# A change to a kernel

A Trainium2 kernel in raw Bass. Each change is traced through the code before it is run; then its result is given, and at the end why.

## The inputs

From the reference program:

~~~python
D_MODEL = 1024
BATCH = 1
SEQ = 128
DEPTH = 2
DEC_BATCH = 1
DEC_SEQ = 512
PAST_LEN = 128
GRID_W = 64
ROPE_THETA = 10000.0
Q_BLOCK = 128
EPS = 1e-6
D_MIX = D_MODEL
GROUP_W = D_MIX // 4
RW_HEADS = 4
RW_HEAD_DIM = GROUP_W // RW_HEADS
RW_DECAY_RANK = 64
RW_ICLR_RANK = 32
RW_GATE_RANK = 128
RW_DECAY_SCALE = 0.6065306597
MLA_HEADS = 4
MLA_NOPE_DIM = 64
MLA_ROPE_DIM = 32
MLA_V_DIM = GROUP_W // MLA_HEADS
MLA_QK_DIM = MLA_NOPE_DIM + MLA_ROPE_DIM
MLA_Q_RANK = 192
MLA_KV_RANK = 128
GQA_HEADS = 4
GQA_KV_HEADS = 2
GQA_HEAD_DIM = GROUP_W // GQA_HEADS
GQA_GROUP = GQA_HEADS // GQA_KV_HEADS
CONV_W = 3
IN_SPLITS = (
    GROUP_W, GROUP_W, GROUP_W,
    RW_DECAY_RANK, RW_DECAY_RANK,
    RW_ICLR_RANK, RW_ICLR_RANK,
    RW_GATE_RANK,
    MLA_Q_RANK, MLA_KV_RANK, MLA_ROPE_DIM,
    GQA_HEADS * GQA_HEAD_DIM, GQA_KV_HEADS * GQA_HEAD_DIM, GQA_KV_HEADS * GQA_HEAD_DIM,
    GROUP_W, GROUP_W, GROUP_W,
)
D_IN = 2720
PEER_HEADS = 8
PEER_N_KEYS = 128
~~~

The reference program's inputs, by name, type and shape:

~~~text
x_prompt: float32 [1, 128, 1024]
x_sample: float32 [1, 512, 1024]
state_rwkv: float32 [1, 2, 2, 4, 64, 64]
cache_mla_ckv: float32 [1, 2, 128, 128]
cache_mla_krope: float32 [1, 2, 128, 32]
cache_gqa_k: float32 [1, 2, 128, 2, 64]
cache_gqa_v: float32 [1, 2, 128, 2, 64]
c: float32 [1, 1024]
c_ctx: float32 [1024]
norm1_g: float32 [2, 1024]
norm2_g: float32 [2, 1024]
w_mod: float32 [2, 1024, 6144]
b_mod: float32 [2, 6144]
w_in: float32 [2, 1024, 2720]
w_out: float32 [2, 1024, 1024]
rw_w0: float32 [2, 2, 256]
rw_wu: float32 [2, 2, 64, 256]
rw_a0: float32 [2, 2, 256]
rw_au: float32 [2, 2, 32, 256]
rw_gu: float32 [2, 128, 256]
rw_kk: float32 [2, 256]
rw_ka: float32 [2, 256]
rw_rk: float32 [2, 4, 64]
rw_gn: float32 [2, 256]
mla_qa_g: float32 [2, 192]
mla_wuq: float32 [2, 192, 384]
mla_kva_g: float32 [2, 128]
mla_wukv: float32 [2, 128, 512]
mla_qn_g: float32 [2, 96]
mla_kn_g: float32 [2, 96]
gqa_qn_g: float32 [2, 64]
gqa_kn_g: float32 [2, 64]
conv_w: float32 [2, 3, 256]
conv_b: float32 [2, 256]
peer_wq: float32 [2, 1024, 2048]
peer_k1: float32 [2, 8, 128, 128]
peer_k2: float32 [2, 8, 128, 128]
peer_u: float32 [2, 16384, 1024]
peer_v: float32 [2, 16384, 1024]
~~~

## The kernel

This version passes the check below. Parts that the changes do not touch are left out, as marked.

~~~python
from contextlib import ExitStack, contextmanager
import numpy as np
import concourse.bass as bass
from concourse import mybir
F32 = mybir.dt.float32
U32 = mybir.dt.uint32
ALU = mybir.AluOpType
ACT = mybir.ActivationFunctionType
AX = mybir.AxisListType
P = 128
DEPTH, D, SEQ, DEC, PAST = 2, 1024, 128, 512, 128
TILES = (SEQ + DEC) // P
# ... lines 13 to 18 left out
DECAY = 0.6065306597
Q_RANK, KV_RANK, ROPE, NOPE = 192, 128, 32, 64
QK = NOPE + ROPE
# ... lines 22 to 28 stand in the diff
ZX, ZB, ZC = 1952, 2208, 2464
ROW_PARTS = [("rw_kk", 256), ("rw_ka", 256), ("wa0", 1024), ("rw_rk", 256), ("rw_gn", 256),
             ("qa_g", 192), ("kva_g", 128), ("qk_g", 768), ("gqa_g", 384),
# ... lines 32 to 45 left out
def constants():
# ... lines 47 to 52 left out
    before = [s < t, s > t]
    for d in range(2):
        put(f"tri{d}", np.concatenate([before[d], before[d] | (s == t)], 1))
        levels = []
        for j in range(7):
            w = 2 ** j
            first, second = (s, t) if d == 0 else (t, s)
            levels.append((s // (2 * w) == t // (2 * w)) & (first // w % 2 == 0) & (second // w % 2 == 1))
        put(f"level{d}", np.concatenate(levels, 1))
        early = (s < 64) if d == 0 else (s >= 64)
        put(f"cum{d}", (before[d] | (s == t)).astype(np.float32) - early)
# ... lines 64 to 66 left out
    pos = np.arange(DEC)
    row, col = (pos // 64).astype(np.float32), (pos % 64).astype(np.float32)
# ... lines 69 to 85 left out
class Order:
    def __init__(self, eng, sem, base=0):
        self.eng, self.sem, self.base, self.n = eng, sem, base, 0
# ... lines 89 to 91 left out
    def mark(self, ins):
        ins.then_inc(self.sem, 1)
        self.n += 1
# ... lines 95 to 98 left out
def stage(nc):
    with ExitStack() as ctx:
        made = []
        def sem(name):
            made.append(ctx.enter_context(nc.semaphore(name, num=FIRST_STAGE_SEMAPHORE + len(made))))
# ... lines 104 to 110 left out
        self.inp, self.out = {}, {}
# ... lines 112 to 127 left out
def stage_begin(nc, m):
    CHUNKS, NB = 4, -(-D_IN // 512)
# ... lines 130 to 139 left out
    with stage(nc) as sem:
# ... lines 141 to 159 left out
        with nc.Block() as block:
            @block.sync
            def _(eng):
# ... lines 163 to 166 left out
                def load_piece(i):
# ... lines 168 to 170 left out
                    eng.dma_start(m.mod_piece[i % BUFFERS], m.inp["w_mod"][l, c * P:(c + 1) * P, part * D:(part + 1) * D]).then_inc(
                        piece_loaded[i % BUFFERS], 16)
                def load_bias(q):
# ... lines 174 to 176 left out
                    eng.dma_start(m.mod_bias[0:1, :], m.inp["b_mod"][l, part * D:(part + 1) * D].unsqueeze(0)).then_inc(bias_loaded, 16)
# ... lines 178 to 188 left out
                eng.dma_start(m.cond[:, :, :], m.inp["cond"]).then_inc(cond_loaded, 16)
                load_chunk(0)
                eng.dma_start(m.const[:, 0:P], m.inp["const"][:, 0:P]).then_inc(ident_loaded, 16)
                for l in range(DEPTH):
                    eng.dma_start(m.norm_g[:, l, :, :], m.inp["norm_g"][l]).then_inc(params_loaded, 16)
                eng.dma_start(m.chunk_bias, m.inp["b_mod"][0, 0:CHUNKS * 512].partition_broadcast(2)).then_inc(params_loaded, 16)
                load_chunk(1)
                eng.dma_start(m.x[:, 0, :], m.inp["x_prompt"][0]).then_inc(x_loaded[0], 16)
                eng.dma_start(m.x[:, 1:TILES, :], m.inp["x_sample"][0].rearrange("(t p) d -> p t d", p=P)).then_inc(x_loaded[1], 16)
# ... lines 198 to 201 left out
                for i in range(NP * KC):
# ... lines 203 to 207 left out
                    if i == 20:
                        eng.dma_start(m.rows[:, :], m.inp["rows"][0].partition_broadcast(P)).then_inc(rows_loaded, 16)
# ... lines 210 to 214 left out
                eng.dma_start(m.const[:, P:], m.inp["const"][:, P:]).then_inc(const_loaded, 16)
# ... lines 216 to 218 left out
            def _(eng):
# ... lines 220 to 226 left out
            def _(eng):
# ... lines 228 to 251 left out
                    eng.activation(m.z[:, t, n * 512:n * 512 + cols], m.ps[:, 4 + i % 4, 0:cols], ACT.Copy).then_inc(kept.sem, kept.one("block", i))
# ... lines 253 to 260 left out
            def _(eng):
# ... lines 262 to 321 left out
                    mm.then_inc(made.sem, made.one("block", i))
# ... lines 323 to 327 left out
            def _(eng):
# ... lines 329 to 354 left out
                def keep_part(q):
# ... lines 356 to 359 left out
                    if v % 2 == 1:
                        col(ins)
                        scale = m.mod_col[l][:, v, :, :]
                        ins = eng.scalar_tensor_tensor(scale, scale, 1.0, bc(m.norm_g[:, l, v // 2, :], 1, 2), ALU.add, ALU.mult)
# ... lines 364 to 392 left out
def stage_norm_project(nc, m, l):
    NB = -(-D_IN // 512)
    XS = m.o
    with stage(nc) as sem:
# ... lines 397 to 410 left out
        with nc.Block() as block:
            @block.sync
            def _(eng):
                src = at_layer(m.inp["w_in"], l).rearrange("(c p) n -> p c n", p=P)
                for n in range(NB):
# ... lines 416 to 419 left out
                    if n == 1:
                        eng.dma_start(m.rows[:, :], m.inp["rows"][l].partition_broadcast(P)).then_inc(rows_loaded, 16)
                        eng.dma_start(m.const[:, P:], m.inp["const"][:, P:]).then_inc(rows_loaded, 16)
                eng.wait_ge(rows_loaded, 32)
            @block.scalar
            def _(eng):
# ... lines 426 to 435 left out
                        kept[1].sem, kept[1].one("block", i // 2))
            @block.gpsimd
            def _(eng):
# ... lines 439 to 442 left out
            def _(eng):
# ... lines 444 to 456 left out
                        kept[0].sem, kept[0].one("block", i // 2))
            @block.tensor
            def _(eng):
# ... lines 460 to 478 left out
                    mm.then_inc(made.sem, made.one("block", i))
def stage_rwkv(nc, m, l):
# ... lines 481 to 495 left out
    with stage(nc) as sem:
        loaded, gate_loaded = sem("rwkv_weights_loaded"), sem("gate_weights_loaded")
# ... lines 498 to 503 left out
        squares = [Marks(sem(f"squares{d}"), "sum") for d in LANES]
# ... lines 505 to 510 left out
        with nc.Block() as block:
            @block.sync
            def _(eng):
                eng.dma_start(m.wu[:, :, :], at_layer(m.inp["rw_wu"], l).rearrange("e r n -> r e n")).then_inc(loaded, 16)
                eng.dma_start(m.au[:, :, :], at_layer(m.inp["rw_au"], l).rearrange("e r n -> r e n")).then_inc(loaded, 16)
                eng.dma_start(m.gu[:, :], at_layer(m.inp["rw_gu"], l)).then_inc(gate_loaded, 16)
                for d in LANES:
# ... lines 518 to 522 left out
                    for par in range(2):
                        eng.dma_start(m.state[d][par * HD:(par + 1) * HD, :, par * HD:(par + 1) * HD],
                                      m.inp["state"][bass.ds(l, 1), d, par].rearrange("l k q v -> (l k) q v")).then_inc(state_loaded[d], 16)
# ... lines 526 to 529 left out
            def _(eng):
                def prepare(part, d, n):
# ... lines 532 to 538 left out
                    elif part == 2:
                        eng.wait_ge(*act[d]("rank_copied", n))
                        if n == 0:
                            eng.wait_ge(loaded, 32)
# ... lines 543 to 658 left out
            def _(eng):
# ... lines 660 to 698 left out
            def _(eng):
                def norm(d, n):
                    eng.wait_ge(*squares[d]("sum", n))
# ... lines 702 to 724 left out
            def _(eng):
# ... lines 726 to 730 left out
                def prepare(part, d, n):
# ... lines 732 to 734 left out
                    if part == 1:
# ... lines 736 to 738 left out
                        eng.tensor_scalar(m.kn[d][:, 0:4], m.kn[d][:, 0:4], EPS, None, ALU.add).then_inc(squares[d].sem, squares[d].one("sum", n))
# ... lines 740 to 751 left out
                    elif part == 4:
                        eng.wait_ge(*act[d]("decays_read", n))
                        eng.tensor_tensor(m.dec[d][:, 3, :], bank(d, 0)[:, 0:GW], m.sg[d][:, 0:GW], ALU.subtract).then_inc(
# ... lines 755 to 796 left out
                def keep(d, n):
                    eng.wait_ge(*pe[d]("end", n))
                    eng.tensor_copy(m.o[:, tile_of(n, d), d * GW:(d + 1) * GW], bank(d, 2)[:, 0:GW]).then_inc(vec[d].sem, vec[d].one("y_kept", n))
                    for q in range(2):
                        ins = eng.scalar_tensor_tensor(m.state[d][:, q, :], bank(d, 3)[:, q * P:(q + 1) * P],
# ... lines 802 to 827 left out
def stage_mix(nc, m, l):
    STEPS = TILES + 1
    with stage(nc) as sem:
        loaded, kept_out, stored = sem("attn_loaded"), sem("caches_kept_out"), sem("caches_stored")
# ... lines 832 to 843 left out
        u_ready, shifted, conv_ordered = sem("conv_u_ready"), sem("conv_u_shifted"), sem("conv_order")
        ident = const(m, "ident")
        def slot(i):
# ... lines 847 to 849 left out
        with nc.Block() as block:
            @block.sync
            def _(eng):
                wuq = at_layer(m.inp["mla_wuq"], l)
                eng.dma_start(m.wuq0, wuq[0:P, :]).then_inc(loaded, 16)
                eng.dma_start(m.wuq1, wuq[P:Q_RANK, :]).then_inc(loaded, 16)
                eng.dma_start(m.wukv, at_layer(m.inp["mla_wukv"], l)).then_inc(loaded, 16)
                eng.dma_start(m.cache_ckv, at_layer(m.inp["cache_mla_ckv"][0], l)).then_inc(loaded, 16)
                eng.dma_start(m.cache_krope, at_layer(m.inp["cache_mla_krope"][0], l)).then_inc(loaded, 16)
                eng.dma_start(m.cache_k, at_layer(m.inp["cache_gqa_k"][0], l).rearrange("t h x -> t (h x)")).then_inc(loaded, 16)
                eng.dma_start(m.cache_v, at_layer(m.inp["cache_gqa_v"][0], l).rearrange("t h x -> t (h x)")).then_inc(loaded, 16)
# ... lines 861 to 866 left out
                u, before, after = m.conv_u, m.conv_before, m.conv_after
                for a, b in ((0, 112), (112, P - 1)):
                    eng.dma_start(before[a + 1:b + 1, :, :], u[a:b, :, :]).then_inc(shifted, 16)
                    eng.dma_start(after[a:b, :, :], u[a + 1:b + 1, :, :]).then_inc(shifted, 16)
                eng.dma_start(before[0:1, 2:TILES, :], u[P - 1:P, 1:TILES - 1, :]).then_inc(shifted, 16)
                eng.dma_start(after[P - 1:P, 1:TILES - 1, :], u[0:1, 2:TILES, :]).then_inc(shifted, 16)
                eng.wait_ge(stored, 32)
                eng.wait_ge(kept_out, 32)
                eng.wait_ge(loaded, 112)
                eng.wait_ge(shifted, 96)
            @block.scalar
            def _(eng):
# ... lines 879 to 914 left out
                def keep_turned(i):
# ... lines 916 to 920 left out
                    eng.activation(m.kTg[:, slot(i) * P:(slot(i) + 1) * P], m.ps[:, 1, 2 * P:3 * P], ACT.Copy).then_inc(
                        turned_kept.sem, turned_kept.one("tile", i))
                def keep_expanded(i):
# ... lines 924 to 927 left out
                    if i == TILES:
                        eng.wait_ge(loaded, 112)
# ... lines 930 to 935 left out
                    eng.activation(m.vm[:, slot(i), :].rearrange("p (h x) -> p h x", h=4), kv[:, :, NOPE:P], ACT.Copy).then_inc(
# ... lines 937 to 979 left out
            def _(eng):
# ... lines 981 to 1007 left out
            def _(eng):
# ... lines 1009 to 1045 left out
                eng.wait_ge(loaded, 112)
# ... lines 1047 to 1060 left out
            def _(eng):
# ... lines 1062 to 1144 left out
def stage_attention(nc, m, l):
# ... lines 1146 to 1156 left out
    with stage(nc) as sem:
# ... lines 1158 to 1164 left out
        with nc.Block() as block:
            @block.sync
            def _(eng):
# ... lines 1168 to 1176 left out
            def _(eng):
                conv = Order(eng, conv_ordered)
                for t in range(TILES):
                    before, after, u = m.conv_before[:, t, :], m.conv_after[:, t, :], m.conv_u[:, t, :]
# ... lines 1181 to 1187 left out
            def _(eng):
# ... lines 1189 to 1228 left out
            def _(eng):
# ... lines 1230 to 1248 left out
            def _(eng):
# ... lines 1250 to 1284 left out
def top16_step(eng, k, values, index, src, scratch):
    if k == 0:
        return eng.max(values[:, 0:8], src)
    if k == 1:
        return eng.max_index(index[:, 0:8], values[:, 0:8], src)
    if k == 2:
        return eng.match_replace(scratch, values[:, 0:8], src, -3e38)
    if k == 3:
        return eng.max(values[:, 8:16], scratch)
    return eng.max_index(index[:, 8:16], values[:, 8:16], scratch)
STORED_BLOCK = 3
KEY_STEPS, PAIR_STEPS = 5, 14
HEAD_PAIR_STEPS = KEY_STEPS + 1 + PAIR_STEPS
SHARE_STEPS = 4
RANK_STEPS = HEADS // 2 * HEAD_PAIR_STEPS + SHARE_STEPS
FETCHED, DENSE = (0, 1, 2), (3, 4)
RANK_ORDER = (0, 3, 4, 1, 2)
ND = len(DENSE)
NT = ND * P
D0 = DENSE[0] * P
CHUNK, SUB = 32, 4
CHUNKS, SUBS = NT // CHUNK, P // SUB
GROUP = 8
TABLE_U, TABLE_V = 4, 3
def rank_step(eng, m, o, sems, pos, i):
# ... lines 1310 to 1319 stand in the diff
            o.mark(eng.tensor_reduce(sums, m.shifted, AX.X, ALU.add))
        elif k == 2:
            o.mark(eng.reciprocal(inverses, sums))
        else:
            share = m.dense_share if dense else m.share
            ins = eng.tensor_tensor(share.rearrange("p (h k) -> p h k", h=HEADS), m.shifted, bc(inverses, 2, TOPK), ALU.mult)
            if dense:
                ins.then_inc(sems.dense_ranked, 1)
            else:
                o.mark(ins)
        return
    if k < KEY_STEPS:
        if k == 0:
            if pos == 0:
                eng.wait_ge(*sems.first_scores("heads", h // 2))
            elif h // 2 == STORED_BLOCK:
                eng.wait_ge(sems.scores_loaded, 16 * pos)
        for c in range(4):
            a = 2 * h + c
            src = m.score_tile[:, a, :] if pos == 0 or h // 2 == STORED_BLOCK else m.score_kept[h // 2][:, t - 1, c, :]
            o.mark(top16_step(eng, k, m.key_v[:, a, :], m.key_i[:, a, :], src, m.scratch[:, c * P:(c + 1) * P]))
        return
    k -= KEY_STEPS
    if k == 0:
        if h == HEADS - 2:
            eng.sem_inc(sems.keys_ranked, 1)
        o.mark(eng.tensor_copy(m.key_f[:, 2 * h:2 * h + 4, :], m.key_i[:, 2 * h:2 * h + 4, :]))
# ... lines 1347 to 1350 left out
    if k == 0:
        for c in range(2):
            o.mark(eng.tensor_tensor(m.cand[:, c, :].rearrange("p (a b) -> p a b", a=TOPK), bc(by_head[:, c, 0, :], 2, TOPK),
# ... lines 1354 to 1360 stand in the diff
        o.mark(eng.tensor_scalar(m.digit_i[:, :, 1, :], m.pos[:, h:h + 2, :], 15, None, ALU.bitwise_and))
    elif k == 8:
        o.mark(eng.tensor_copy(m.digit_f, m.digit_i.rearrange("p c d k -> p (c d) k")))
    elif k == 9:
        o.mark(eng.tensor_tensor(m.onehot, bc(m.digit_f, 3, TOPK), bc(bc(const(m, "iota", 0, TOPK), 1, TOPK), 1, 4), ALU.is_equal))
    elif k == 10:
        o.mark(eng.tensor_tensor(m.onehot, m.onehot, bc(m.key_f[:, 2 * h:2 * h + 4, :], 2, TOPK), ALU.mult))
    elif k == 11:
        o.mark(eng.tensor_reduce(m.number, m.onehot, AX.X, ALU.add))
    elif k == 12 and dense:
        if h == 0 and DENSE.index(t) > 0:
            eng.wait_ge(*sems.unit_made("unit", turn_unit(DENSE.index(t) - 1)))
        o.mark(eng.tensor_copy(m.dense_key.rearrange("p d (h k) -> p h d k", h=HEADS)[:, h:h + 2, :, :], number))
    elif k == 12:
        o.mark(eng.scalar_tensor_tensor(number[:, :, 0, :], number[:, :, 0, :], float(NKEY), number[:, :, 1, :], ALU.mult, ALU.add))
    elif not dense:
# ... lines 1377 to 1394 stand in the diff
        self.scores_loaded, self.keys_ranked = sem("next_scores_loaded"), sem("keys_ranked")
# ... lines 1396 to 1408 stand in the diff
    WQ_ORDER = (2, 3, 0, 1)
    ADD_BEFORE = {2: 2, 7: 3, 12: 4, 17: 5, 22: 6, 26: 7, 28: 8, 30: 9}
    RSTD_BEFORE = {9: 1, 19: 2, 27: 3, 31: 4}
# ... lines 1412 to 1418 stand in the diff
        w_out_loaded = sem("w_out_loaded")
        o_first_turned, o_first_kept_a, o_first_kept_v = Marks(sem("o_first_turned"), "half"), sem("o_first_kept_scalar"), sem("o_first_kept_vector")
# ... lines 1421 to 1427 left out
        first_q, first_q_kept = Marks(sem("first_queries_made"), "block"), Marks(sem("first_queries_kept"), "block")
# ... lines 1429 to 1432 left out
        used_v, used_t = sem("rows_used_by_vector"), sem("rows_used_by_tensor")
# ... lines 1434 to 1437 left out
        unit_made, unit_kept = sems.unit_made, Marks(sem("unit_kept"), "unit")
# ... lines 1439 to 1442 left out
        def place_of(j):
            r, use, _ = ring_place(j)
            per_layer = sum(ring_place(i)[0] == r for i in range(NROWS))
            return m.ring[r], m.row_loaded[r], 16 * (l * per_layer + use + 1)
        def row_here(eng, j):
            slot, loaded, value = place_of(j)
            eng.wait_ge(loaded, value)
            return slot
        def gate_part(b):
            return m.gate_group[b // GROUP % 2].rearrange("p (c i t) -> p c i t", i=GROUP, t=CHUNK)[:, :, b % GROUP, :]
        with nc.Block() as block:
            @block.sync
            def _(eng):
                w_out = at_layer(m.inp["w_out"], l).rearrange("(c p) n -> p c n", p=P)
                src = at_layer(m.inp["peer_wq"], l).rearrange("(c p) n -> p c n", p=P)
                eng.dma_start(m.we[1], w_out[:, :, 512:1024]).then_inc(w_out_loaded, 16)
                eng.dma_start(m.wq_first[0], src[:, :, 0:512]).then_inc(wq_first_loaded[0], 16)
                eng.dma_start(m.keys, at_layer(m.inp["keys"], l)).then_inc(keys_loaded, 16)
# ... lines 1461 to 1464 left out
                for p, n in enumerate(WQ_ORDER):
# ... lines 1466 to 1473 left out
                def load_scores(pos):
                    eng.wait_ge(sems.keys_ranked, pos)
                    eng.dma_start(m.score_tile[:, PER * STORED_BLOCK:PER * (STORED_BLOCK + 1), :], m.scores[RANK_ORDER[pos] - 1]).then_inc(
                        sems.scores_loaded, 16)
# ... lines 1478 to 1487 left out
                def load_u(b):
                    if b >= TABLE_U:
                        eng.wait_ge(*unit_made("unit", block_unit(b - TABLE_U)))
                    eng.dma_start(m.table_u[b % TABLE_U], m.inp["peer_ut"][l, b]).then_inc(u_loaded[b % TABLE_U], 16)
                def load_v(b):
                    if b >= TABLE_V:
                        eng.wait_ge(v_used, b - TABLE_V + 1)
                    eng.dma_start(m.table_v[b % TABLE_V], m.inp["peer_v"][l, b * P:(b + 1) * P, :]).then_inc(v_loaded[b % TABLE_V], 16)
# ... lines 1496 to 1504 left out
                eng.wait_ge(*unit_made("unit", build_unit(ND - 1, SUBS - 1)))
# ... lines 1506 to 1511 left out
                late_scores = sum(block_behind(b) < 76 for b in range(NKEY))
# ... lines 1513 to 1521 left out
                if l + 1 == DEPTH:
                    for n, t in enumerate(FETCHED + DENSE):
# ... lines 1524 to 1528 left out
            def _(eng):
                SLOT_OF_WQ = 4
                def add_output(i):
                    t, n = i // 2, i % 2
                    x = m.x[:, t, n * 512:(n + 1) * 512]
                    eng.wait_ge(*out_gated("block", i))
                    eng.tensor_tensor(x, x, m.out_tmp[i % 2], ALU.add).then_inc(out_added.sem, out_added.one("block", i))
                def rstd(t):
                    eng.wait_ge(*squares("tile", t))
                    eng.tensor_scalar(m.small[:, 8 + t:9 + t], m.small[:, t:t + 1], EPS, None, ALU.add).then_inc(
                        eps_added.sem, eps_added.one("tile", t))
                    eng.wait_ge(*eps_added("tile", t))
                    eng.tensor_tensor(m.small[:, 16 + t:17 + t], m.small[:, 8 + t:9 + t], m.neg_half[:, 0:1], ALU.pow).then_inc(
                        rstd_ready.sem, rstd_ready.one("tile", t))
# ... lines 1543 to 1571 stand in the diff
                    eng.wait_ge(*out_added("block", 2 * t + 1))
                    if t >= 2:
                        eng.wait_ge(*tile_turned("tile", t - 2))
# ... lines 1575 to 1587 left out
                def keep_first(n):
                    eng.wait_ge(*first_q("block", n))
                    if n > 0:
                        eng.wait_ge(*first_s("block", n - 1))
                    eng.activation(m.q_first, m.ps[:, 6, :], ACT.Copy).then_inc(first_q_kept.sem, first_q_kept.one("block", n))
                    eng.wait_ge(*first_s("block", n))
                    eng.activation(m.score_tile[:, PER * n:PER * (n + 1), :].rearrange("p j n -> p (j n)"), m.ps[:, 7, :],
                                   ACT.Copy).then_inc(sems.first_scores.sem, sems.first_scores.one("heads", n))
# ... lines 1596 to 1627 left out
                    keep_rest_s(PER * (n + 1) - 1)
                def exp_best(pos):
                    eng.wait_ge(sems.best_shifted, pos + 1)
# ... lines 1631 to 1637 stand in the diff
                    eng.wait_ge(*unit_made("unit", u))
                    at = slice(d * P, (d + 1) * P)
                    eng.activation(m.slot_rows[:, 0:2, at], m.ps[:, 6 + u % 2, 0:2 * P].rearrange("p (k x) -> p k x", k=2), ACT.Copy)
# ... lines 1641 to 1644 left out
                def first_onehot(d, b):
                    n = SUBS * d + b
                    if n >= 2:
                        eng.wait_ge(*unit_made("unit", build_unit((n - 2) // SUBS, (n - 2) % SUBS)))
# ... lines 1649 to 1660 left out
                def keep_build(d, b):
                    u, c = build_unit(d, b), (d * P + b * SUB) // CHUNK
                    eng.wait_ge(*unit_made("unit", u))
                    if b * SUB % CHUNK == 0 and c >= 2:
                        eng.wait_ge(gates_stored[c % 2], 16 * (c // 2))
                    to = m.gate_chunk[c % 2].rearrange("p (i t) -> p t i", t=CHUNK)[:, b * SUB % CHUNK:b * SUB % CHUNK + SUB, :]
                    eng.activation(to, m.ps[:, 6 + u % 2, :].rearrange("p (t i) -> p t i", t=SUB), ACT.Copy).then_inc(
                        unit_kept.sem, unit_kept.one("unit", u))
                    if b % 2 == 0 and b + 2 < SUBS:
                        first_onehot(d, b + 2)
                def keep_rows(t, b):
# ... lines 1672 to 1678 stand in the diff
                    u = block_unit(b)
                    if b == 0:
                        for stored in gates_stored:
# ... lines 1682 to 1684 left out
                        eng.wait_ge(v_used, b - 1)
                    eng.activation(m.dense_acts[b % 2], m.ps[:, 6 + u % 2, 0:NT], ACT.Gelu_apprx_tanh).then_inc(
# ... lines 1687 to 1692 stand in the diff
                        gelu(0, 1)
                    if k == HALF:
                        eng.wait_ge(weights_ready, 2)
# ... lines 1696 to 1714 stand in the diff
                        exp_best(3)
                    if k == SLOTS + SHARES_BEHIND[4]:
                        exp_best(4)
                    if k == LATE_TURN:
                        keep_rows(2, 0)
                        keep_rows(2, 1)
                    for b in BLOCK_BEHIND[k]:
                        keep_block(b)
                    if k % (2 * SLOTS) == SLOTS - 1:
                        gelu(1 + k // (2 * SLOTS), 1)
            @block.tensor
            def _(eng):
# ... lines 1727 to 1731 left out
                def rest_queries(j):
# ... lines 1733 to 1735 left out
                    if j == 1:
                        eng.wait_ge(*sems.first_scores("heads", NB - 1))
# ... lines 1738 to 1764 left out
                    mm.then_inc(out_made.sem, out_made.one("block", i))
# ... lines 1766 to 1777 left out
                def first(n):
# ... lines 1779 to 1791 left out
                    mm.then_inc(first_q.sem, first_q.one("block", n))
# ... lines 1793 to 1797 left out
                    else:
                        eng.wait_ge(*sems.first_scores("heads", n - 1))
# ... lines 1800 to 1802 left out
                    mm.then_inc(first_s.sem, first_s.one("block", n))
# ... lines 1804 to 1847 left out
                def turn_keys(d):
                    u = turn_unit(d)
                    to = bank_free(u)
                    eng.wait_ge(sems.dense_ranked, d + 1)
# ... lines 1852 to 1854 left out
                def build_gates(d, b):
                    u, n = build_unit(d, b), SUBS * d + b
# ... lines 1857 to 1865 left out
                def turn_rows(t, b):
                    u = row_unit(t, b)
                    to = bank_free(u)
                    for c in range(4):
                        mm = eng.transpose(to[:, c * P:(c + 1) * P], m.hT[:, 4 * b + c, t * P:(t + 1) * P], ident)
                    mm.then_inc(unit_made.sem, unit_made.one("unit", u))
# ... lines 1872 to 1878 left out
                def dense_sums(b):
                    eng.wait_ge(acts_ready, b + 1)
                    eng.wait_ge(v_loaded[b % TABLE_V], 16 * (b // TABLE_V + 1))
                    if b == 0:
                        eng.wait_ge(used_v, SLOTS)
                    for d in range(ND):
                        for n in range(2):
                            mm = eng.matmul(m.ps[:, 2 * d + n, :], m.dense_acts[b % 2][:, d * P:(d + 1) * P], m.table_v[b % TABLE_V][:, n * 512:(n + 1) * 512],
# ... lines 1887 to 1905 stand in the diff
                for b in range(NKEY):
                    if b == BLOCKS_BEFORE_TURN:
                        turn_rows(2, 0)
                        turn_rows(2, 1)
# ... lines 1910 to 1914 left out
            def _(eng):
# ... lines 1916 to 1923 left out
                                      ALU.mult).then_inc(out_gated.sem, out_gated.one("block", i))
# ... lines 1925 to 1938 left out
                                            m.mod_col[l][:, 3, 0, c:c + 1], m.mod_col[l][:, 2, 0, c:c + 1], ALU.mult, ALU.add)
                ins.then_inc(h_first, 1)
# ... lines 1941 to 1947 stand in the diff
                        else:
                            eng.wait_ge(*unit_kept("unit", row_unit(i, 1)))
                    row_j = row_here(eng, j)
                    eng.tensor_tensor_reduce(row_j, row_j, h_first_rows if i == 0 else m.h_row, 1.0, 0.0, ALU.mult, ALU.add,
                                             m.acts[:, k:k + 1]).then_inc(used_v, 1)
                def half(ap, h):
                    return ap[:, h * HALF:(h + 1) * HALF]
                def weigh(i, h):
                    if i > 0:
                        eng.wait_ge(used_t, SLOTS)
                    o.after(0)
                    eng.wait_ge(gelu_ready, 2 * i + h + 1)
# ... lines 1960 to 1966 stand in the diff
                    else:
                        eng.wait_ge(used_v, rows_used(j)[0] - 1)
                        ins = eng.scalar_tensor_tensor(m.row_sum, row_j, m.weight[:, k:k + 1], m.row_sum, ALU.mult, ALU.add)
                    ins.then_inc(used_v, 1)
                def residual(t, total):
                    res(eng.tensor_tensor(m.sum, total, m.gate[:, 1, min(t, 1), :], ALU.mult))
                    res(eng.tensor_tensor(m.x[:, t, :], m.x[:, t, :], m.sum, ALU.add))
                def sum_in_banks(b):
                    return m.ps[:, b:b + 2, :].rearrange("p b n -> p (b n)")
                def onehots(d, b):
                    n, at = SUBS * d + b, d * P + b * SUB
                    if n >= 2:
                        eng.wait_ge(*unit_made("unit", build_unit((n - 2) // SUBS, (n - 2) % SUBS)))
# ... lines 1980 to 1986 stand in the diff
                                                    m.slot_rows[:, 2, at + i:at + i + 1], ALU.is_equal, ALU.mult)
                        ins.then_inc(first_by_vector, 1)
                    eng.tensor_tensor(m.second_onehot[n % 2], bc(const(m, "iota"), 1, SUB), bc(m.slot_rows[:, 1, at:at + SUB], 2, NKEY),
                                      ALU.is_equal).then_inc(second_ready, 1)
# ... lines 1991 to 1996 left out
                def rank(pos, first, last):
                    for i in range(first, last):
                        rank_step(eng, m, o, sems, pos, i)
                SPREAD = 2 * TOPK
                GATE_BEHIND = {1: 3, 6: 4, 11: 5, 17: 6, 20: 7, 22: 8, 24: 9}
                def spread_steps(k):
                    i = HEAD_PAIR_STEPS * (1 + k // SPREAD) + k % SPREAD
                    return k >= SPREAD and k % SPREAD < HEAD_PAIR_STEPS and i < RANK_STEPS - SHARE_STEPS, i
                rank(0, 0, HEAD_PAIR_STEPS)
                gate_output(2)
                for k in range(SLOTS):
                    dot(0, k)
                    if k in GATE_BEHIND:
                        gate_output(GATE_BEHIND[k])
                    if 18 <= k < 28:
                        rank(0, HEAD_PAIR_STEPS + 2 * (k - 18), HEAD_PAIR_STEPS + 2 * (k - 17))
                    due, i = spread_steps(k)
                    if due:
# ... lines 2015 to 2040 stand in the diff
                        weigh(1, 0)
                    for b in BLOCK_BEHIND[k]:
                        dense_block(b)
                for k in range(SLOTS):
# ... lines 2045 to 2047 left out
                    if 8 <= k < 8 + RANK_STEPS - SHARE_STEPS:
                        rank(4, k - 8, k - 7)
                    elif 0 <= k - SHARES_BEHIND[4] < SHARE_STEPS:
# ... lines 2051 to 2057 stand in the diff
                    if k == 104:
                        weigh(2, 0)
                    for b in BLOCK_BEHIND[2 * SLOTS + k]:
                        dense_block(b)
                for k in range(SLOTS):
# ... lines 2063 to 2065 left out
                    for b in BLOCK_BEHIND[3 * SLOTS + k]:
                        dense_block(b)
                eng.wait_ge(used_v, rows_used(NROWS - 1)[0])
                residual(2, m.row_sum)
                eng.wait_ge(v_used, NKEY)
                for d, t in enumerate(DENSE):
                    residual(t, sum_in_banks(2 * d))
def at_layer_rows(table):
    return table.rearrange("l e d -> (l e) d")
def place(nc, ctx, m):
    def sb(name, shape, dt=F32):
        return ctx.enter_context(nc.sbuf_tensor(name, shape, dt))
    m.x = sb("x", [P, TILES, D])
    m.o = sb("o", [P, TILES, D])
    m.hT = sb("hT", [P, KC, TOK])
    m.z = sb("z", [P, TILES, D_IN])
    m.rows = sb("rows", [P, NROW])
    m.const = sb("const", [P, NCONST])
    m.gate = sb("gate", [P, 2, 2, D])
    mod_col = sb("mod_col", [P, DEPTH, 4, 2, KC])
    m.mod_col = [mod_col[:, l, :, :, :] for l in range(DEPTH)]
    m.norm_g = sb("norm_g", [P, DEPTH, 2, KC])
    m.cond = sb("cond", [P, KC, 2])
    m.small = sb("small", [P, 32])
    m.neg_half = sb("neg_half", [P, 16])
    wall = sb("w", [P, 2 * KC * 512])
# ... lines 2092 to 2101 left out
    m.latT = sb("latT", [P, 384])
    m.cond_tanh = m.latT[:, 256:256 + 2 * KC].rearrange("p (c s) -> p c s", c=KC)
    m.state = [sb(f"state{d}", [P, 2, P]) for d in range(2)]
    m.state_in = [sb(f"state_in{d}", [P, 2, P]) for d in range(2)]
    m.gu = sb("gu", [P, GW])
    hall = m.hT[:, :, :].rearrange("p c n -> p (c n)")
    lane = []
    for d, (region, at) in enumerate(((wall, 0), (hall, 0))):
        lane.append(region[:, at:at + 5120])
# ... lines 2111 to 2115 left out
    for d in range(2):
# ... lines 2117 to 2132 left out
        m.bd.append(b[:, 768:1024])
        m.kk.append(b[:, 1024:1280])
        m.tmp.append(b[:, 1280:1536])
        m.kn.append(sb(f"kn{d}", [P, 8]))
        m.ends.append(sb(f"ends{d}", [P, 4]))
        m.wdT.append(m.o[0:64, d, 512:640])
        m.adT.append(m.o[0:32, d, 640:768])
# ... lines 2140 to 2166 left out
    m.keys = wall[:, 0:2048].rearrange("p (j n) -> p j n", j=2 * HEADS)
# ... lines 2168 to 2171 left out
    m.key_v = oall[:, 0:256].rearrange("p (j n) -> p j n", j=2 * HEADS)
    m.key_f = oall[:, 256:512].rearrange("p (j n) -> p j n", j=2 * HEADS)
    m.scratch = oall[:, 512:1024]
    m.cand = oall[:, 1024:1536].rearrange("p (c n) -> p c n", c=2)
    m.onehot = oall[:, 1536:2560].rearrange("p (d k j) -> p d k j", d=4, k=TOPK)
    m.best = oall[:, 2560:2688].rearrange("p (h n) -> p h n", h=HEADS)
    m.shifted = oall[:, 2688:2816].rearrange("p (h n) -> p h n", h=HEADS)
# ... lines 2179 to 2181 left out
    ints = sb("ints", [P, 512], U32)
    m.key_i = ints[:, 0:256].rearrange("p (j n) -> p j n", j=2 * HEADS)
    m.pos = ints[:, 256:384].rearrange("p (h n) -> p h n", h=HEADS)
    m.digit_i = ints[:, 384:448].rearrange("p (c d k) -> p c d k", c=2, d=2)
    m.experts = sb("experts", [P, 2, SLOTS], U32)
    m.q_first = oall[:, 3072:3584]
    m.diag = oall[:, 3072:4096].rearrange("p (s n) -> p s n", s=DIAGS)
    m.q_rest = oall[:, 4096:5120].rearrange("p (b n) -> p b n", b=2)
    m.row_sum, m.sum, m.h_row = wall[:, 6144:7168], oall[:, 1536:2560], oall[:, 4096:5120]
# ... lines 2191 to 2196 stand in the diff
    m.gate_chunk = [wall[:, 4096:8192], zall[:, 8 * D:12 * D]]
    m.gate_group = [wall[:, 4096:4096 + GROUP * NT], m.rows[:, 2048:2048 + GROUP * NT]]
    m.dense_acts = [wall[:, 7168 + b * NT:7168 + (b + 1) * NT] for b in range(2)]
    m.table_u = [zall[:, (8 + b) * D:(9 + b) * D].rearrange("p (c n) -> p c n", c=KC) for b in range(TABLE_U)]
    m.table_v = [zall[:, 12 * D:13 * D], wall[:, 0:1024], wall[:, 1024:2048]]
    m.row_loaded = [ctx.enter_context(nc.semaphore(f"row_loaded{s}")) for s in range(RING)]
# ... lines 2203 to 2213 left out
IN = ["x_prompt", "x_sample", "cache_mla_ckv", "cache_mla_krope", "cache_gqa_k", "cache_gqa_v",
      "b_mod", "w_mod", "w_in", "w_out", "rw_wu", "rw_au", "rw_gu", "mla_wuq", "mla_wukv", "peer_wq",
      "peer_u", "peer_v"]
def layout(inputs):
# ... lines 2218 to 2230 left out
    a["rows"] = np.concatenate([parts[k] for k, _ in ROW_PARTS], 1)
    s = g["state_rwkv"][0].reshape(DEPTH, 2, 2, 2, HD, HD)
    a["state"] = np.ascontiguousarray(s.transpose(0, 1, 3, 5, 2, 4))
    keys = np.stack([g["peer_k1"], g["peer_k2"]], 2).reshape(DEPTH, 2 * HEADS, NKEY, P)
    a["keys"] = np.ascontiguousarray(keys.transpose(0, 3, 1, 2))
    a["peer_ut"] = np.ascontiguousarray(g["peer_u"].reshape(DEPTH, NKEY, NKEY, KC, P).transpose(0, 1, 4, 3, 2))
# ... lines 2237 to 2240 left out
def declare(nc, arrays):
    m = Memory()
    for name, a in arrays.items():
        m.inp[name] = nc.dram_tensor("in_" + name, a.shape, F32, kind="ExternalInput").ap()
# ... lines 2245 to 2260 left out
~~~

## The check

Each version is built for the chip and then run in the instruction-level simulator with its race detector on. The run must end, and the outputs must be finite and agree with the reference within bounds. A version can fail by a data race, a semaphore race, a deadlock, NaN or inf, wrong values, a read of memory that it has not written, or a refusal by the build. The simulator fills memory that was never written with NaN and refuses most reads of bytes that still belong to an earlier tile.

## Change 1, to the kernel above

~~~diff
--- before.py
+++ after.py
@@ -22,7 +22,7 @@
 HEADS, NKEY, TOPK, NEXP = 8, 128, 16, 128 * 128
 SLOTS = HEADS * TOPK
 RING, DIAGS = 13, 8
-LATE_RING, EARLY_ROWS = 8, 169
+LATE_RING, EARLY_ROWS = 8, 182
 FIRST_STAGE_SEMAPHORE = 160
 ZR, ZK, ZV, ZWD, ZAD, ZGD = 0, 256, 512, 768, 896, 960
 ZQC, ZCKV, ZKR, ZQG, ZKG, ZVG = 1088, 1280, 1408, 1440, 1696, 1824
@@ -1310,10 +1310,11 @@
     o.after(0)
     t, dense = RANK_ORDER[pos], RANK_ORDER[pos] in DENSE
     h, k = 2 * (i // HEAD_PAIR_STEPS), i % HEAD_PAIR_STEPS
+    best = m.best_kept if t == 1 else m.best
     if h == HEADS:
         sums, inverses = m.share_sum[:, 0:HEADS], m.share_sum[:, HEADS:2 * HEADS]
         if k == 0:
-            eng.tensor_tensor(m.shifted, m.best, m.best[:, :, 0:1].broadcast_to((P, HEADS, TOPK)), ALU.subtract).then_inc(
+            eng.tensor_tensor(m.shifted, best, best[:, :, 0:1].broadcast_to((P, HEADS, TOPK)), ALU.subtract).then_inc(
                 sems.best_shifted, 1)
         elif k == 1:
             eng.wait_ge(sems.best_exp_ready, pos + 1)
@@ -1354,7 +1355,7 @@
                                      bc(by_head[:, c, 1, :], 1, TOPK), ALU.add))
     elif k < 6:
         for c in range(2):
-            o.mark(top16_step(eng, k - 1, m.best[:, h + c, :], m.pos[:, h + c, :], m.cand[:, c, :], m.scratch[:, c * 256:(c + 1) * 256]))
+            o.mark(top16_step(eng, k - 1, best[:, h + c, :], m.pos[:, h + c, :], m.cand[:, c, :], m.scratch[:, c * 256:(c + 1) * 256]))
     elif k == 6:
         o.mark(eng.tensor_scalar(m.digit_i[:, :, 0, :], m.pos[:, h:h + 2, :], 4, None, ALU.logical_shift_right))
     elif k == 7:
@@ -1377,18 +1378,38 @@
         eng.tensor_scalar(m.experts[:, FETCHED.index(t) % 2, h * TOPK:(h + 2) * TOPK].rearrange("p (c k) -> p c k", c=2), number[:, :, 0, :],
                           row(m, "expert_base"), None, ALU.add).then_inc(sems.experts_ready, 1)
 ROW_UNITS = 2
-FIRST_ROW, LAST_ROW, LATE_TURN = 40, 508, 200
+FIRST_ROW, LAST_ROW, LATE_TURN = 57, 508, 200
+FIRST_TURN, FIRST_BUILD = 62, 64
 def block_behind(b):
     return FIRST_ROW + b * (LAST_ROW - FIRST_ROW) // NKEY
 def turn_unit(d):
-    return d * (1 + SUBS + ROW_UNITS)
+    return ROW_UNITS + d * (1 + SUBS)
 def build_unit(d, b):
     return turn_unit(d) + 1 + b
 BLOCKS_BEFORE_TURN = sum(block_behind(b) < LATE_TURN for b in range(NKEY))
 def row_unit(t, b):
-    return (1 + SUBS if t == 1 else 2 * (1 + SUBS) + ROW_UNITS + BLOCKS_BEFORE_TURN) + b
+    return (0 if t == 1 else ROW_UNITS + 2 * (1 + SUBS) + BLOCKS_BEFORE_TURN) + b
 def block_unit(b):
     return 2 * (1 + SUBS) + ROW_UNITS + b + (ROW_UNITS if b >= BLOCKS_BEFORE_TURN else 0)
+def row_requests():
+    order = [(0, 0, k) for k in range(SLOTS)]
+    mixed = 0
+    for k in range(SLOTS):
+        order.append((0, 1, k))
+        if 16 <= k < 64 and k % 3 == 0 or k >= 64 and k % 2 == 1:
+            order.append((1, 0, mixed))
+            mixed += 1
+    order += [(1, 0, k) for k in range(mixed, SLOTS)] + [(1, 1, k) for k in range(SLOTS)]
+    return order + [(2, phase, k) for phase in range(2) for k in range(SLOTS)]
+REQUESTS = row_requests()
+REQUEST_OF = {r: j for j, r in enumerate(REQUESTS)}
+def by_tensor(j):
+    return REQUESTS[j][:2] == (0, 1)
+def ring_place(j):
+    if j < EARLY_ROWS:
+        return j % RING, j // RING, j - RING if j >= RING else None
+    i = j - EARLY_ROWS
+    return i % LATE_RING, EARLY_ROWS // RING + i // LATE_RING, j - LATE_RING if i >= LATE_RING else EARLY_ROWS - RING + i
 class RankSemaphores:
     def __init__(self, sem):
         self.first_scores = Marks(sem("first_scores_kept"), "heads")
@@ -1396,13 +1417,8 @@
         self.experts_ready, self.best_shifted, self.best_exp_ready = sem("experts_ready"), sem("best_shifted"), sem("best_exp_ready")
         self.dense_ranked, self.unit_made = sem("dense_tile_ranked"), Marks(sem("unit_made"), "unit")
 def rows_used(j):
-    by_t = min(max(j + 1 - SLOTS, 0), SLOTS)
+    by_t = sum(by_tensor(i) for i in range(j + 1))
     return j + 1 - by_t, by_t
-def ring_place(j):
-    if j < EARLY_ROWS:
-        return j % RING, j // RING, j - RING if j >= RING else None
-    i = j - EARLY_ROWS
-    return i % LATE_RING, EARLY_ROWS // RING + i // LATE_RING, j - LATE_RING if i >= LATE_RING else EARLY_ROWS - RING + i
 def stage_experts(nc, m, l):
     NB, PER = 4, 4
     OUTS = 2 * TILES
@@ -1412,7 +1428,7 @@
     NROWS = len(FETCHED) * 2 * SLOTS
     HALF, LATE_HALF = SLOTS // 2, 6
     SHARES_BEHIND = {3: 96, 4: 88}
-    EARLY_BUILD = {54 + 2 * b: b for b in range(SUBS)}
+    EARLY_BUILD = {FIRST_BUILD + 2 * b: b for b in range(SUBS)}
     BLOCK_BEHIND = {r: [b for b in range(NKEY) if block_behind(b) == r] for r in range(4 * SLOTS)}
     with stage(nc) as sem:
         sems = RankSemaphores(sem)
@@ -1543,29 +1559,26 @@
                 add_output(0)
                 add_output(1)
                 rstd(0)
-                for i in range(len(FETCHED)):
-                    for phase, table in enumerate((m.inp["peer_u"], m.inp["peer_v"])):
-                        for k in range(SLOTS):
-                            j = (2 * i + phase) * SLOTS + k
-                            if phase == 0 and k % (2 * TOPK) == 0:
-                                eng.wait_ge(sems.experts_ready, HEADS // 2 * i + k // (2 * TOPK) + 1)
-                            if j in ADD_BEFORE:
-                                add_output(ADD_BEFORE[j])
-                            if j in RSTD_BEFORE:
-                                rstd(RSTD_BEFORE[j])
-                            if j == SLOT_OF_WQ:
-                                eng.wait_ge(*first_q("block", 1))
-                            before = ring_place(j)[2]
-                            if before is not None:
-                                by_v, by_t = rows_used(before)
-                                old_phase = before // SLOTS
-                                if old_phase == 1:
-                                    eng.wait_ge(used_t, by_t)
-                                else:
-                                    eng.wait_ge(used_v, by_v)
-                            slot, loaded, _ = place_of(j)
-                            eng.indirect_dma_start(slot, None, at_layer_rows(table),
-                                                   bass.IndirectOffsetOnAxis(ap=m.experts[:, i % 2, k:k + 1], axis=0)).then_inc(loaded, 16)
+                for j, (i, phase, k) in enumerate(REQUESTS):
+                    table = m.inp["peer_v"] if phase else m.inp["peer_u"]
+                    if phase == 0 and k % (2 * TOPK) == 0:
+                        eng.wait_ge(sems.experts_ready, HEADS // 2 * i + k // (2 * TOPK) + 1)
+                    if j in ADD_BEFORE:
+                        add_output(ADD_BEFORE[j])
+                    if j in RSTD_BEFORE:
+                        rstd(RSTD_BEFORE[j])
+                    if j == SLOT_OF_WQ:
+                        eng.wait_ge(*first_q("block", 1))
+                    before = ring_place(j)[2]
+                    if before is not None:
+                        by_v, by_t = rows_used(before)
+                        if by_tensor(before):
+                            eng.wait_ge(used_t, by_t)
+                        else:
+                            eng.wait_ge(used_v, by_v)
+                    slot, loaded, _ = place_of(j)
+                    eng.indirect_dma_start(slot, None, at_layer_rows(table),
+                                           bass.IndirectOffsetOnAxis(ap=m.experts[:, i % 2, k:k + 1], axis=0)).then_inc(loaded, 16)
             @block.scalar
             def _(eng):
                 def square(t):
@@ -1631,7 +1644,7 @@
                     eng.activation(m.shifted, m.shifted, ACT.Exp).then_inc(sems.best_exp_ready, 1)
                 def gelu(i, h):
                     at = slice(h * HALF, (h + 1) * HALF)
-                    eng.wait_ge(used_v, rows_used(2 * i * SLOTS + (h + 1) * HALF - 1)[0])
+                    eng.wait_ge(used_v, rows_used(REQUEST_OF[i, 0, (h + 1) * HALF - 1])[0])
                     eng.activation(m.cube[:, at], m.acts[:, at], ACT.Gelu_apprx_tanh).then_inc(gelu_ready, 1)
                 def keep_turned(d):
                     u = turn_unit(d)
@@ -1672,7 +1685,7 @@
                     u = row_unit(t, b)
                     eng.wait_ge(*unit_made("unit", u))
                     if t > 1:
-                        eng.wait_ge(used_v, rows_used(2 * SLOTS * (t - 1) + SLOTS - 1)[0])
+                        eng.wait_ge(used_v, rows_used(REQUEST_OF[t - 1, 0, SLOTS - 1])[0])
                     eng.activation(m.h_row[:, b * 512:(b + 1) * 512], m.ps[:, 6 + u % 2, :], ACT.Copy).then_inc(
                         unit_kept.sem, unit_kept.one("unit", u))
                 def keep_block(b):
@@ -1687,6 +1700,8 @@
                         unit_kept.sem, unit_kept.one("unit", u))
                 exp_best(0)
                 gelu(0, 0)
+                keep_rows(1, 0)
+                keep_rows(1, 1)
                 eng.wait_ge(weights_ready, 1)
                 for k in range(SLOTS):
                     if k == DIAGS:
@@ -1696,19 +1711,19 @@
                     if k >= DIAGS:
                         eng.wait_ge(used_t, k - DIAGS + 1)
                     eng.activation(m.diag[:, k % DIAGS, :], const(m, "ident"), ACT.Copy, scale=m.weight[:, k:k + 1]).then_inc(diags_ready, 1)
-                    if k == 48:
+                    if k == FIRST_TURN + 1:
                         exp_best(1)
-                    if k == 54:
+                    if k == FIRST_TURN + 4:
                         keep_turned(0)
-                    if k - 4 in EARLY_BUILD:
-                        keep_build(0, EARLY_BUILD[k - 4])
-                keep_rows(1, 0)
-                keep_rows(1, 1)
+                    if k - 5 in EARLY_BUILD:
+                        keep_build(0, EARLY_BUILD[k - 5])
+                for b in range(EARLY_BUILD[SLOTS - 6] + 1, SUBS):
+                    keep_build(0, b)
                 exp_best(2)
                 keep_turned(1)
+                for b in range(SUBS):
+                    keep_build(1, b)
                 for k in range(4 * SLOTS):
-                    if k < SUBS:
-                        keep_build(1, k)
                     if k % (2 * SLOTS) == HALF + 2:
                         gelu(1 + k // (2 * SLOTS), 0)
                     if k == SHARES_BEHIND[3]:
@@ -1887,19 +1902,19 @@
                                             start=(b == 0), stop=(b == NKEY - 1))
                     mm.then_inc(v_used, 1)
                 eng.wait_ge(*rest_s_kept("list", PER * NB - 1))
+                turn_rows(1, 0)
+                turn_rows(1, 1)
                 for k in range(SLOTS):
                     eng.wait_ge(diags_ready, k + 1)
-                    row_j = row_here(eng, SLOTS + k)
+                    row_j = row_here(eng, REQUEST_OF[0, 1, k])
                     for n in range(2):
                         mm = eng.matmul(m.ps[:, 4 + n, :], m.diag[:, k % DIAGS, :], row_j[:, n * 512:(n + 1) * 512],
                                         start=(k == 0), stop=(k == SLOTS - 1))
                     mm.then_inc(used_t, 1)
-                    if k == 52:
+                    if k == FIRST_TURN:
                         turn_keys(0)
                     if k in EARLY_BUILD:
                         build_gates(0, EARLY_BUILD[k])
-                turn_rows(1, 0)
-                turn_rows(1, 1)
                 turn_keys(1)
                 for b in range(SUBS):
                     build_gates(1, b)
@@ -1941,7 +1956,7 @@
                 for c in range(5, KC):
                     keep_rest_o(c)
                 def dot(i, k):
-                    j = 2 * i * SLOTS + k
+                    j = REQUEST_OF[i, 0, k]
                     if k == 0:
                         if i == 0:
                             eng.wait_ge(first_turned, 1)
@@ -1960,7 +1975,7 @@
                     eng.tensor_tensor(half(m.weight, h), half(m.cube, h), half(m.share, h), ALU.mult).then_inc(weights_ready, 1)
                     eng.wait_ge(weights_ready, 2 * i + h + 1)
                 def add_row(i, k):
-                    j = (2 * i + 1) * SLOTS + k
+                    j = REQUEST_OF[i, 1, k]
                     row_j = row_here(eng, j)
                     if k == 0:
                         ins = eng.tensor_scalar(m.row_sum, row_j, m.weight[:, k:k + 1], None, ALU.mult)
@@ -1980,7 +1995,7 @@
                     if b == 0:
                         eng.wait_ge(*unit_kept("unit", turn_unit(d)))
                     if n == 0:
-                        eng.wait_ge(used_t, EARLY_ROWS - SLOTS)
+                        eng.wait_ge(used_t, rows_used(EARLY_ROWS - 1)[1])
                     if n % 2 == 1:
                         for i in range(SUB):
                             ins = eng.tensor_scalar(m.first_onehot[1][:, i, :], const(m, "iota"), m.slot_rows[:, 0, at + i:at + i + 1],
@@ -2015,26 +2030,30 @@
                         rank(0, i, i + 1)
                 rank(0, RANK_STEPS - SHARE_STEPS, RANK_STEPS)
                 weigh(0, 0)
-                rank(1, 0, 4)
+                rank(3, 0, 4)
                 weigh(0, 1)
-                rank(1, 4, RANK_STEPS)
+                rank(3, 4, HEAD_PAIR_STEPS)
                 for i in range(RANK_STEPS):
-                    rank(2, i, i + 1)
-                    if i >= 8 and i % 2 == 0 and i < 8 + 2 * SUBS:
-                        onehots(0, (i - 8) // 2)
-                rank(3, 0, HEAD_PAIR_STEPS)
-                for k in range(SLOTS):
+                    rank(1, i, i + 1)
+                    if i % 5 == 3 and i // 5 < 16:
+                        dot(1, i // 5)
+                rank(3, HEAD_PAIR_STEPS, 2 * HEAD_PAIR_STEPS)
+                for b in range(SUBS):
+                    rank(2, b * RANK_STEPS // SUBS, (b + 1) * RANK_STEPS // SUBS)
+                    onehots(0, b)
+                    dot(1, 16 + b)
+                for b in range(SUBS):
+                    onehots(1, b)
+                    rank(3, 2 * HEAD_PAIR_STEPS + b * HEAD_PAIR_STEPS // SUBS, 2 * HEAD_PAIR_STEPS + (b + 1) * HEAD_PAIR_STEPS // SUBS)
+                    if b % 4 == 3:
+                        dot(1, 48 + b // 4)
+                for k in range(56, SLOTS):
                     dot(1, k)
-                    if k < SUBS:
-                        onehots(1, k)
-                    if k == 6:
+                    if k == 58:
                         eng.wait_ge(used_t, SLOTS)
                         residual(0, sum_in_banks(4))
-                    if 8 <= k < 18:
-                        rank(3, HEAD_PAIR_STEPS + 2 * (k - 8), HEAD_PAIR_STEPS + 2 * (k - 7))
-                    due, i = spread_steps(k)
-                    if due:
-                        rank(3, i, i + 1)
+                    if 58 <= k < 68:
+                        rank(3, 3 * HEAD_PAIR_STEPS + 2 * (k - 58), 3 * HEAD_PAIR_STEPS + 2 * (k - 57))
                     if SHARES_BEHIND[3] <= k < SHARES_BEHIND[3] + SHARE_STEPS:
                         rank(3, RANK_STEPS - SHARE_STEPS + k - SHARES_BEHIND[3], RANK_STEPS - SHARE_STEPS + k - SHARES_BEHIND[3] + 1)
                     if k == 104:
@@ -2051,7 +2070,7 @@
                         rank(4, RANK_STEPS - SHARE_STEPS + k - SHARES_BEHIND[4], RANK_STEPS - SHARE_STEPS + k - SHARES_BEHIND[4] + 1)
                     for b in BLOCK_BEHIND[SLOTS + k]:
                         dense_block(b)
-                eng.wait_ge(used_v, rows_used(4 * SLOTS - 1)[0])
+                eng.wait_ge(used_v, rows_used(REQUEST_OF[1, 1, SLOTS - 1])[0])
                 residual(1, m.row_sum)
                 for k in range(SLOTS):
                     dot(2, k)
@@ -2191,6 +2210,7 @@
     m.ring = [zall[:, s * D:(s + 1) * D] for s in range(RING)]
     m.acts, m.cube, m.weight, m.share = m.state[0][:, 0, :], m.state[0][:, 1, :], m.state[1][:, 0, :], m.state[1][:, 1, :]
     m.dense_key, m.dense_share = m.state_in[0], m.state_in[1][:, 0, :]
+    m.best_kept = sb("best_kept", [P, HEADS, TOPK])[:, :, :]
     m.slot_rows, m.minus_share = sb("slot_rows", [P, 3, NT]), m.rows[:, 2048:2048 + NT]
     m.second_onehot = [zall[:, (12 * D) + b * 512:(12 * D) + (b + 1) * 512].rearrange("p (t n) -> p t n", t=SUB) for b in range(2)]
     m.first_onehot = [wall[:, b * 512:(b + 1) * 512].rearrange("p (t n) -> p t n", t=SUB) for b in range(2)]
~~~

### Trace

1. The hunks, in order.
 - `EARLY_ROWS` goes from 169 to 182.
 - `rank_step` uses `m.best_kept` for tile 1 and `m.best` otherwise, in the share step and the top-16 steps.
 - `FIRST_ROW` becomes 57. New `FIRST_TURN` is 62 and `FIRST_BUILD` is 64. Units are renumbered so tile 1's rows come first.
 - `REQUESTS`, `REQUEST_OF` and `by_tensor` give a mixed order of row fetches. `rows_used` counts by it and `ring_place` moves.
 - `EARLY_BUILD` becomes `64 + 2b`.
 - The gpsimd fetch loop follows `REQUESTS`, with waits on `used_t` or `used_v`.
 - Scalar: the `used_v` expressions of `gelu` and `keep_rows` change; `keep_rows(1, *)` moves early; `exp_best(1)` is at k = 63, `keep_turned(0)` at 66 and `keep_build(0, b)` at k = 69 + 2b; the remaining builds follow the loop, then `exp_best(2)`, `keep_turned(1)` and all `keep_build(1, *)`.
 - Tensor: `turn_rows(1, *)` comes first and `turn_keys(0)` is at k = 62.
 - Vector: `dot` and `add_row` indices, the `onehots` wait, and a new interleaving of ranks, onehots and dots.
 - `best_kept` is a new SBUF tensor of 8 x 16 x 4 = 512 bytes per partition.

2. Request order. `(0,0,k)` takes j = 0..127. Extra dots follow k = 18, 21, ..., 63 (16 of them) and odd k from 65 to 127 (32 of them). So `(1,0,0)` is j = 147, `(1,0,m)` is 147 + 4m up to 207, `(1,0,16+n)` is 210 + 3n up to 303, and `(0,1,127)` is j = 302. `(1,0,48)` starts at j = 304. Each triple appears once, and the total is 768 = `NROWS`.

3. Ring. 182 = 14 x 13, so each slot has 14 early uses. The late ring starts at slot 0 with use 14, and its first `before` is 169 + i, which lies in slot i. Row 181 is `(0,1,44)` and `rows_used(181)` is (137, 45). The `onehots` wait on `used_t` of 45 therefore covers slot 12, which `second_onehot` overlays. Slot 10 last holds j = 179, a vector row (`dot(1, 8)`), and scalar's `gate_chunk[1]` writes begin at build 8. That build follows onehots that vector issues long after `dot(1, 8)`. VectorE's queue is strict FIFO by the Trainium skill's PSUM page, though its VectorE page warns that same-engine data visibility needs a semaphore. The `used_v` waits of gpsimd also pass row 179 when slots of the late ring advance, but they do not cover scalar directly. This stays a small doubt and no finding.

4. Do vector rows complete in the counted order? Dots of tile 1 are issued as 0..15 (i = 3, 8, ..., 78 of `rank(1)`), 16..47, 48..55, then 56..127. That is ascending, matching `REQUESTS`, so `used_v` values agree.

5. Does tile 1's first head pair clobber tile 3's data? `rank(3, 0, 20)` leaves results in `best_kept[:, 0:2]` while `rank(1, ...)` writes `m.best`. Keys, positions and candidates are used inside one head pair only. `best_kept` is filled for all heads at steps k < 6 of the four pairs before the share step reads it. The `best_shifted` order stays pos 0, 1, 2, 3, 4. Closed.

6. First trips of the mixed phase. `dot(1, 0)` waits for `unit_kept` of row unit 1, written by scalar's early `keep_rows(1, 1)`, whose unit tensor makes before its k loop. `dot(1, 15)` at i = 78 needs j = 207, whose slot's former row 199 is `dot(1, 13)`; the tensor rows needed are at most k = 57. Tensor blocks only after k = 62, in `turn_keys(0)`, on `dense_ranked` of 1. Scalar reaches `exp_best(1)` at k = 63, which needs `used_t` of 56. `rank(1)` step 81 then gets `best_exp_ready` of 2, and step 83 raises `dense_ranked`. No cycle here.

7. Middle trip, b = 10 of the tile 3 build. Vector runs `rank(2, 26, 28)`, then `onehots(0, 10)`, which waits for build 8, made by tensor after k = 80. Row `(0,1,80)` is j = 232, and its slot's predecessor 224 is long used. Vector has already issued dots through 25 (j = 237). Scalar keeps build 8 at k = 85, which needs `used_t` of 78. Experts 6 for j = 258 was raised by `rank(3, 20, 40)`. This trip runs.

8. Last trips, b = 30 and 31. `RANK_STEPS` is 4 x 20 + 4 = 84. For b = 30 the range is 30*84//32 = 78 to 31*84//32 = 81: steps 78, 79 and 80. Step 80 is the share step k = 0 and raises `best_shifted` to 3. For b = 31 the range is 81 to 84, issued before `onehots(0, 31)`. Step 81 has h = 8 = `HEADS` and k = 1, so it meets `eng.wait_ge(sems.best_exp_ready, pos + 1)` with pos = 2, a wait for 3.

9. Who raises `best_exp_ready` to 3? Only `exp_best`, by `eng.activation(m.shifted, m.shifted, ACT.Exp).then_inc(sems.best_exp_ready, 1)`. The first three calls on scalar are `exp_best(0)` before the loop, `exp_best(1)` at k = 63, and `exp_best(2)` after
 `for b in range(EARLY_BUILD[SLOTS - 6] + 1, SUBS): keep_build(0, b)`.
 `EARLY_BUILD[122]` is 29, so that loop keeps builds 30 and 31 first. `keep_build(0, 31)` executes `eng.wait_ge(*unit_made("unit", u))` with u = `build_unit(0, 31)` = 3 + 31 = 34.

10. Can unit 34 be made without vector's next call? Tensor calls `build_gates(0, 31)` after k = 126. Its wait lines are left out, but its operands for n = 31 are `first_onehot[1]` and `second_onehot[1]`. Both are written by vector in `onehots(0, 31)`, with `then_inc(first_by_vector, 1)` and `then_inc(second_ready, 1)`. A build without those waits would read one-hots of n = 29. In the old schedule, `onehots(0, 31)` came at i = 70 of `rank(2)`, ahead of step 81, so scalar could keep every build before `exp_best(2)`. Here the call stands behind step 81.

11. The cycle: vector at `rank(2)` step 81 waits for scalar's `exp_best(2)`; scalar at `keep_build(0, 31)` waits for tensor's unit 34; tensor at `build_gates(0, 31)` waits for vector's `onehots(0, 31)`, which is after step 81 in program order. `exp_best(1)` leaves the count at 2, and neither engine can skip ahead in its stream. No timing avoids this.

12. Remaining places. The tile 1 rows in banks 6 and 7 are written after `rest_s_kept`. `h_row` shares bytes with `q_rest`, whose last scores are kept by then. Tile 1's stored scores are needed only at `rank(3)` step 60, after `rank(2)` ended, in the order of `keys_ranked`. The 512 extra bytes are small. Nothing here fails before step 11.

13. Weighing. The circular wait is certain and is met in the first layer's experts stage, before any output of the stage is complete. The slot 10 doubt is only possible. The forecast is a hang with vector, scalar and tensor each waiting on the next.

Verdict before the run: it deadlocks (chance of passing: 3 in 100).

### Result

The version deadlocked.

~~~text
DeadlockException: Deadlock detected!
simulate(): machine quiescent with 20 timeline(s) still parked — deadlock:
  core 0 I-10991: parked on SemWait { wait: SyncWait { sync_type: semaphore, id: 167, ant_name: Some("unit_made"), wait_mode: sem_ge_imm, wait_value: Some(35), wait_reg: None }, receive_overhead_ns: 8 }
  core 0 I-12971: parked on SemWait { wait: SyncWait { sync_type: semaphore, id: 208, ant_name: Some("second_onehot_ready"), wait_mode: sem_ge_imm, wait_value: Some(32), wait_reg: None }, receive_overhead_ns: 12 }
  core 0 I-16686: parked on SemWait { wait: SyncWait { sync_type: semaphore, id: 165, ant_name: Some("best_exp_ready"), wait_mode: sem_ge_imm, wait_value: Some(3), wait_reg: None }, receive_overhead_ns: 7 }
[cut]
~~~

## Trying a fix

Step 11 found this circle. The printed waits are its three sides: scalar on `unit_made` 35 (unit 34), tensor on `second_onehot_ready` 32, vector on `best_exp_ready` 3. A repair must let `exp_best(2)` run before `keep_build(0, 31)`; moving that call leaves vector's new interleaving whole.

~~~diff
--- before.py
+++ after.py
@@ -1718,7 +1718,7 @@
                     if k - 5 in EARLY_BUILD:
                         keep_build(0, EARLY_BUILD[k - 5])
+                exp_best(2)
                 for b in range(EARLY_BUILD[SLOTS - 6] + 1, SUBS):
                     keep_build(0, b)
-                exp_best(2)
                 keep_turned(1)
                 for b in range(SUBS):
~~~

`exp_best(2)` needs `best_shifted` of 3, raised by step 80 at b = 30, before `onehots(0, 30)`. Scalar's loop ends with build 29, so nothing it awaits lies behind step 81. Vector then issues `onehots(0, 31)`, and builds 30 and 31 follow. No count or buffer changes. The remaining risk is a fault in the later mixed dots or in the ring overlays that the deadlock hid; the row counts recounted from the code show none. Chance of passing: 77 in 100.

The patched version passed the check.

The run passed, so the circle is gone and no later fault showed; it was not a run on a chip. The patch cures the fault: the interleaving stays, and of scalar's calls only keeps 30 and 31 moved from before `exp_best(2)` to behind it. "A repair must let `exp_best(2)` run before `keep_build(0, 31)`" is too strong: issuing `onehots(0, b)` before `rank(2, ...)` in vector's loop would also open the circle, though that was not run.

## Why change 1 failed

The rule comes from the code: each engine's stream stops at its semaphore wait, so a call that answers another engine cannot stand behind a wait that needs that engine's later work. Before the change, `onehots(0, 31)` at i = 70 of `rank(2)` stood ahead of step 81. A chip would hang too, as the Trainium skill's page on debugging hangs lists unsatisfiable semaphore waits as a cause; not run there.

The trace in hindsight. Steps 8 to 11 decided it: the 78, 81, 84 boundaries, the wait for 3, unit 34 and the order inside b = 31 all recount correctly. Step 10 rested on left-out wait lines of `build_gates`, which it said; the semaphore `second_onehot_ready` in the message settles that. The slot 10 doubt of step 3 can be closed through gpsimd: before fetching row 207 it waits for `used_v` of 142, past the 137 of `dot(1, 8)`. Tensor needs row 232, fetched later, before build 8, and scalar waits for that build. Step 12's claims about kept scores rest partly on left-out lines; the patched version keeps that schedule and passed.

To carry over. When a rank or build schedule is spread over a loop, find each step that waits for another engine's answer and list what that engine must finish first in its own stream. Whatever that work needs from the waiting engine, directly or through a third, must be issued before the step, at the last trip above all.
